# A change to a kernel

A Trainium2 kernel in Tile. Each change is traced through the code before it is run; then its result is given, and at the end why.

## The inputs

From the reference program:

~~~python
D_MODEL = 2048
BATCH = 1
SEQ = 256
DEPTH = 1
MLSTM_HEADS = 4
MLSTM_QK_DIM = 256
MLSTM_V_DIM = 512
MLSTM_QK_WIDTH = MLSTM_HEADS * MLSTM_QK_DIM
MLSTM_WIDTH = MLSTM_HEADS * MLSTM_V_DIM
CHUNK = 64
N_GATE_COLS = 4 * MLSTM_HEADS
LRU_WIDTH = D_MODEL
LRU_BLOCKS = 16
LRU_BLOCK_DIM = LRU_WIDTH // LRU_BLOCKS
LRU_C = 8.0
CONV_W = 4
CONV_LEFT = 2
N_DIR = 2
NORM_EPS = 1e-6
N_IN = 2 * MLSTM_QK_WIDTH + 3 * MLSTM_WIDTH + N_GATE_COLS + 2 * LRU_WIDTH + 2 * D_MODEL
kernel_name = "hybrid_mlstm_rglru_gated_parallel_encoder"
_drawn_inputs = setup_inputs
def setup_inputs(seed: int = 0) -> dict:
    key = jax.random.key(seed)
    ks = jax.random.split(key, 16)
    f32 = jnp.float32
    nrm = lambda k, shape, scale: jax.random.normal(k, shape, f32) * scale
    x = jax.random.normal(ks[0], (BATCH, SEQ, D_MODEL), f32)
    norm_g = 1.0 + nrm(ks[1], (DEPTH, D_MODEL), 0.02)
    w_in = nrm(ks[2], (DEPTH, D_MODEL, N_IN), D_MODEL ** -0.5)
    i_bias = nrm(ks[3], (DEPTH, 2 * MLSTM_HEADS), 0.1)
    f_bias = 3.0 + 3.0 * jax.random.uniform(ks[4], (DEPTH, 2 * MLSTM_HEADS), f32)
    b_if = jnp.concatenate([i_bias, f_bias], axis=-1)
    head_g = 1.0 + nrm(ks[5], (DEPTH, MLSTM_WIDTH), 0.02)
    conv_w = nrm(ks[6], (DEPTH, CONV_W, LRU_WIDTH), CONV_W ** -0.5)
    conv_b = nrm(ks[7], (DEPTH, LRU_WIDTH), 0.02)
    w_rg = nrm(ks[8], (DEPTH, N_DIR, 2, LRU_BLOCKS, LRU_BLOCK_DIM, LRU_BLOCK_DIM), LRU_BLOCK_DIM ** -0.5)
    b_rg = nrm(ks[9], (DEPTH, N_DIR, 2, LRU_WIDTH), 0.02)
    u = jax.random.uniform(ks[10], (DEPTH, N_DIR, LRU_WIDTH), f32, 0.9, 0.999)
    lru_lambda = jnp.log(u) - jnp.log1p(-u)
    w_branch_a = nrm(ks[11], (DEPTH, MLSTM_WIDTH, D_MODEL), MLSTM_WIDTH ** -0.5)
    w_branch_b = nrm(ks[12], (DEPTH, LRU_WIDTH, D_MODEL), LRU_WIDTH ** -0.5)
    w_out = nrm(ks[13], (DEPTH, D_MODEL, D_MODEL), D_MODEL ** -0.5)
    final_g = 1.0 + nrm(ks[14], (D_MODEL,), 0.02)
    return {"x": x, "norm_g": norm_g, "w_in": w_in, "b_if": b_if, "head_g": head_g,
            "conv_w": conv_w, "conv_b": conv_b, "w_rg": w_rg, "b_rg": b_rg,
            "lru_lambda": lru_lambda, "w_branch_a": w_branch_a, "w_branch_b": w_branch_b,
            "w_out": w_out, "final_g": final_g}
def setup_inputs(seed=0):
    import zlib
    import numpy as np
    out = dict(_drawn_inputs(seed))
    spreads = {}
    factors = {'norm_g': 4.261, 'head_g': 8.0, 'b_rg': 8.0, 'final_g': 2.783}
    for name, (base, spread) in spreads.items():
        noise = np.random.default_rng([zlib.crc32(name.encode()), seed]).standard_normal(out[name].shape)
        drawn = base * np.exp(spread * noise) if base else spread * noise
        out[name] = __import__('jax').numpy.asarray(drawn.astype(out[name].dtype))
    for name, factor in factors.items():
        out[name] = (out[name] * factor).astype(out[name].dtype)
    return out
~~~

## The kernel

This version passes the check below. Parts that the changes do not touch are left out, as marked.

~~~python
from contextlib import ExitStack
import numpy as np
import concourse.bass as bass
import concourse.tile as tile
from concourse import mybir
from concourse.masks import make_identity
from concourse._compat import with_exitstack
F32 = mybir.dt.float32
F32R = mybir.dt.float32r
AF = mybir.ActivationFunctionType
ALU = mybir.AluOpType
ACT = mybir.EngineType.Activation
P = 128
S = 256
D = 2048
KT = D // P
NB = 512
KC = 2
HP = 10000000
NH = 4
EPS = 1e-6
NEG = -1e30
S_WB, S_GB, S_GA, S_WA = [((0, 2, 4), (0, 2, 4))] * 4
S_OZ = (((4, 0), (2, 4)), ((4,), (1,)), ((4, 0), (2, 5)), ((4, 0), (0, 2)))
S_V = (((4,), (4,)), ((4,), (4,)))
S_WO = (0, 1, 2, 4)
L_WB, L_GB, L_GA, L_WA = ((0, 2, 4), (0, 2, 4)), ((0, 2, 4), (0, 2, 4)), ((0, 2, 4), (0, 2, 4)), ((0, 2, 4), (1, 3, 5))
L_WO = (0, 2, 4, 6)
LEAD = 3
H_FORMS = (4, 0)
LATE = {(st, p): (k[p], l[p]) for st, k, l in (("wb", S_WB, L_WB), ("gb", S_GB, L_GB), ("ga", S_GA, L_GA), ("wa", S_WA, L_WA))
        for p in range(2)}
LATE["wo", 0] = (S_WO, L_WO)
PLAN = (dict(Y=('c0', '', '', 'c1',),
             V=('', '', 'c2 c3', 'g0', '', '', 'g1', '', '', '', 'g2 g3',),
             O=('', '', 'e0 e1', '', '', '', 'r1', 'r0 s0',),
             X=('m0', 'm1 f0', 's1', '', 'h f1',)),
        dict(Y=('', 'c0', '', 'c1',),
             O=('', '', 'c2 g0', '', '', '', '', 'c3 g1 g2', '', 'g3', '', 'e0',),
             X=('m0', 'e1 r0 m1', '', 'r1', 's1 f0', 's0 f1', '', 'h',)))
FIRST = ('', '', 'y0', 'y1',)
PK_NORM, PK_HEAD, PK_CB, PK_CW, PK_BRG, PK_LAM = 0, 1, 2, 3, 7, 11
BLK_Q, BLK_K, BLK_V, BLK_O, BLK_Z, BLK_XB, BLK_ZB, BLK_GA, BLK_GB = 0, 2, 4, 8, 12, 16, 20, 24, 28
def f(ap):
    return ap.bitcast(F32)
@with_exitstack
def hybrid_encoder(ctx: ExitStack, tc: tile.TileContext, x, xt, pk, bif, fg, wg, wi, wr, wa, wb, wo, wq, out):
    nc = tc.nc
    pe, act, dve, pool, sp = nc.tensor, nc.scalar, nc.vector, nc.gpsimd, nc.sync
    cst = ctx.enter_context(tc.tile_pool(name="cst", bufs=1))
    slot = ctx.enter_context(tc.tile_pool(name="slot", bufs=1))
    wp = ctx.enter_context(tc.tile_pool(name="wp", bufs=1))
    hp = ctx.enter_context(tc.tile_pool(name="hp", bufs=1))
    pacc = ctx.enter_context(tc.tile_pool(name="pacc", bufs=2, space=bass.MemoryType.PSUM))
    paux = ctx.enter_context(tc.tile_pool(name="paux", bufs=1, space=bass.MemoryType.PSUM))
    uid = [0]
    def name(n):
        uid[0] += 1
        return f"{n}_{uid[0]}"
    def ct(shape, n, dt=F32):
        return cst.tile(shape, dt, tag=n, name=n)
    def sl(tag, dt=F32, cols=4096):
        return slot.tile([P, cols], dt, tag=tag, name=name("s" + tag))
    auxn = [0]
    def aux(i=None):
        if i is None:
            i = auxn[0] % 4
            auxn[0] += 1
        return paux.tile([P, NB], F32, tag=f"aux{i}", name=name("aux"))
    def acc_pair():
        t = pacc.tile([P, 2 * NB], F32, tag="acc", name=name("acc"))
        return [t[:, :NB], t[:, NB:]], t
    def urgent():
        uid[0] += 1
        return tc.high_priority(offset=HP - 30 * uid[0])
    class Cols:
        def __init__(self, tiles, width):
            self.tiles, self.width = tiles, width
        def __call__(self, a, b):
            i = a // self.width
            return self.tiles[i][:, a - i * self.width:b - i * self.width]
    queue, lanes = [], []
    last_dma, last_copy, last_sub = [None], [None], [None]
    def tick():
        if queue:
            c = queue.pop(0)
            if c is not None:
                c()
        for lane in lanes:
            for c in lane.pop(0) if lane else ():
                c()
    def drain_to(fn):
        while fn in queue:
            tick()
    def drain():
        while queue or any(lanes):
            tick()
        lanes.clear()
    first_dma = [None]
    rawn, extra = [0], [True]
    def raw_tile():
        i = rawn[0] % 7
        rawn[0] += 1
        if i < 2 and extra[0]:
            return wp.tile([P, KC * NB], F32, tag=f"sum{i}", name=name("raw"))
        return wp.tile([P, KC * NB], F32, tag="raw", name=name("raw"), bufs=5)
    sumn = [0]
    def sum_tile():
        i = sumn[0] % 3
        sumn[0] += 1
        if i < 2:
            return wp.tile([P, KC * NB], F32, tag=f"sum{i}", name=name("sum"))
        return hp.tile([P, 2 * NB], F32, tag="vhi", name=name("sum"))
    plan, at = [], [0]
    def stage(g):
        staged, kq, v, b11 = g
        with urgent():
            r1 = sum_tile()
            sp.dma_start(r1, v[:, :2 * NB])
            bh, bl = b11()
            act.copy(bh, r1[:, :NB])
            dve.tensor_sub(bl, r1[:, :NB], f(bh))
            pool.dma_start(r1, v[:, NB:3 * NB], accum_op=ALU.add)
        staged[kq] = r1, bh, bl
    def advance():
        at[0] += 1
        while plan and plan[0][0] - LEAD < at[0]:
            stage(plan.pop(0)[1])
    def load_chunk(src, dst=None, tag="w", bufs=4, parts=1, between=()):
        with urgent():
            raw = raw_tile()
            if dst is None:
                hi = wp.tile([P, KC * NB], F32R, tag=tag + "hi", name=name(tag + "hi"), bufs=bufs)
                lo = wp.tile([P, KC * NB], F32R, tag=tag + "lo", name=name(tag + "lo"), bufs=bufs)
            else:
                hi, lo = dst
            w = KC * NB // parts
            for i in range(parts):
                r = slice(i * w, (i + 1) * w)
                last_dma[0] = (act if between and i == 0 else sp).dma_start(raw[:, r], src[:, r]).ins
                if i == 0:
                    first_dma[0] = last_dma[0]
            for i in range(parts):
                r = slice(i * w, (i + 1) * w)
                if i < len(between):
                    between[i]()
                last_copy[0] = act.copy(hi[:, r], raw[:, r]).ins
                last_sub[0] = dve.tensor_sub(lo[:, r], raw[:, r], f(hi[:, r])).ins
        return hi, lo
    def block_nat(src, xhi, xlo):
        ps, _ = acc_pair()
        for kq in range(KT // KC):
            tick()
            advance()
            hi, lo = load_chunk(src[kq])
            for kk in range(KC):
                k = kq * KC + kk
                wh, wl = hi[:, kk * NB:(kk + 1) * NB], lo[:, kk * NB:(kk + 1) * NB]
                for tb in range(2):
                    o = k * S + tb * P
                    a, b = xhi(o, o + P), xlo(o, o + P)
                    pe.matmul(ps[tb], a, wh, start=(k == 0), stop=False)
                    pe.matmul(ps[tb], a, wl, start=False, stop=False)
                    pe.matmul(ps[tb], b, wh, start=False, stop=(k == KT - 1))
        return ps
    def four(v):
        return v.rearrange("p (a b) -> p a b", b=S)
    def pair(src, xhi, xlo, forms, kqs, dst, b11, epilogue, sums=None, places=None, calm=False, gsrc=None, staged={}):
        aps = []
        accs = [acc_pair()[1] for _ in range(2)]
        banks = [[v[:, :NB], v[:, NB:]] for v in accs]
        began = set()
        places = places or kqs
        rest = [kq for kq in range(KT // KC) if kq not in kqs]
        seq = [kqs[places.index(i)] if i in places else rest.pop(0) for i in range(KT // KC)]
        kl = seq[-1]
        def mm(ps, a, b, wh, wl, stop):
            pe.matmul(ps, a, wh, start=id(ps) not in began, stop=False)
            began.add(id(ps))
            pe.matmul(ps, a, wl, start=False, stop=False)
            pe.matmul(ps, b, wh, start=False, stop=stop)
        def split(hi, lo, v):
            act.copy(hi, v)
            dve.tensor_sub(lo, v, f(hi))
        def wpair():
            return [wp.tile([P, KC * NB], F32R, tag=t, name=name(t), bufs=4) for t in ("whi", "wlo")]
        def products(kq, last):
            lf, rt_ = slice(0, NB), slice(NB, 2 * NB)
            with urgent():
                if kq in staged:
                    t1, bh, bl = staged[kq]
                    r2 = raw_tile()
                    sp.dma_start(r2, gsrc[kq][:, 2 * NB:])
                    v2 = four(r2)
                    t1 = four(t1)
                    t2 = four(hp.tile([P, 2 * NB], F32, tag="vlo", name=name("t")))
                else:
                    r1, r2 = raw_tile(), raw_tile()
                    if gsrc:
                        sp.dma_start(r1, gsrc[kq][:, :2 * NB])
                        sp.dma_start(r2, gsrc[kq][:, 2 * NB:])
                    else:
                        sp.dma_start(r1, src[0][kq])
                        sp.dma_start(r2, src[1][kq])
                    bh, bl = b11()
                    split(bh, bl, r1[:, lf])
                    if sums:
                        t1, t2 = sums()
                    else:
                        t1, t2 = [four(hp.tile([P, 2 * NB], F32, tag=t, name=name("t"))) for t in ("vhi", "vlo")]
                    v1, v2 = four(r1), four(r2)
                    dve.tensor_add(t1[:, :2], v1[:, 2:], v1[:, :2])
                    dve.tensor_add(t1[:, 2:], v2[:, :2], v1[:, 2:])
                h1, l1 = wpair()
                split(four(h1), four(l1), t1)
                dve.tensor_add(t2[:, :2], t1[:, :2], v2[:, :2])
                dve.tensor_add(t2[:, 2:], v2[:, 2:], t2[:, :2])
                h2, l2 = wpair()
                split(four(h2), four(l2), t2)
                h3, l3 = wpair()
                split(h3, l3, r2)
            fm = forms[kq]
            def xb(kk, tb):
                o = (kq * KC + kk) * S + tb * P
                return xhi(o, o + P), xlo(o, o + P)
            def sf(i):
                return [v[:, i * P:(i + 1) * P] for v in fm]
            if not aps:
                aps.extend(aux(i) for i in range(4))
            p1, p5, p7, p6 = aps
            mm(p1, *xb(0, 0), bh, bl, last)
            mm(p5, *sf(0), h1[:, lf], l1[:, lf], last)
            mm(p7, *sf(2), h1[:, rt_], l1[:, rt_], last)
            mm(p6, *sf(1), h2[:, lf], l2[:, lf], last)
            mm(banks[0][1], *xb(1, 1), h2[:, rt_], l2[:, rt_], False)
            mm(banks[0][0], *xb(1, 0), h3[:, rt_], l3[:, rt_], False)
            mm(banks[1][0], *sf(3), h3[:, lf], l3[:, lf], False)
        def plain(kq, jj):
            hi, lo = load_chunk(src[jj][kq])
            for kk in range(KC):
                o = (kq * KC + kk) * S
                c = slice(kk * NB, (kk + 1) * NB)
                for tb in range(2):
                    mm(banks[jj][tb], xhi(o + tb * P, o + tb * P + P), xlo(o + tb * P, o + tb * P + P),
                       hi[:, c], lo[:, c], kq == kl and kk == KC - 1)
        last = max(places)
        for i, kq in enumerate(seq[:last + 1]):
            if gsrc:
                advance()
            if kq in kqs:
                products(kq, i == last)
            else:
                for jj in range(2):
                    if lanes or not aps:
                        tick()
                    plain(kq, jj)
        p1, p5, p7, p6 = aps
        if not dst:
            dst.extend(hp.tile([P, 2 * NB], F32, tag=t, name=name(t)) for t in ("to", "zz"))
        (d11, d21), (d12, d22) = [(v[:, :NB], v[:, NB:]) for v in dst]
        with urgent():
            act.copy(d11, p1)
            dve.tensor_add(d12, p6, d11)
            dve.tensor_add(d21, p7, d12)
            dve.tensor_sub(d12, p5, d12)
            dve.tensor_sub(d22, p5, d21)
        for jj in range(2):
            for kq in seq[last + 1:]:
                tick()
                plain(kq, jj)
            with urgent():
                dve.tensor_add(dst[jj], dst[jj], accs[jj])
                if not calm:
                    epilogue(jj)
            if calm:
                epilogue(jj)
    def halves(t, i):
        return t[:, i * 1024:i * 1024 + NB], t[:, i * 1024 + NB:(i + 1) * 1024]
    def make_form(fm, full=None, parts=None, temp=None):
        u = xp.rearrange("p a b -> p (a b)") if temp is None else temp
        if full is None:
            full = u[:, NB:2 * NB]
            hi, lo = parts
            v = full if len(hi.shape) == 2 else full.rearrange("p (k s) -> p k s", s=S)
            dve.tensor_add(v, f(hi), f(lo))
        a11, a21, a12, a22 = [full[:, i * P:(i + 1) * P] for i in range(4)]
        s1, s2, s3, s4 = [u[:, i * P:(i + 1) * P] for i in range(4)]
        dve.tensor_sub(s1, a21, a22)
        dve.tensor_sub(s2, s1, a11)
        dve.tensor_sub(s3, a11, a21)
        dve.tensor_add(s4, a12, s2)
        act.copy(fm[0], u[:, :NB])
        dve.tensor_sub(fm[1], u[:, :NB], f(fm[0]))
    def block_first(src, xhi, xlo, pre=()):
        ps, _ = acc_pair()
        for kq in range(KT // KC):
# ... lines 297 to 310 left out
        return ps
    def half_tr(src, half, after=None, turn=False):
        ps, both = acc_pair()
        for kq in range(4):
# ... lines 315 to 328 left out
    def fold(dst, both):
        t = hp.tile([P, NB], F32, tag="fold", name=name("fold"), bufs=1)
        t3 = t.rearrange("p (m s) -> p m s", m=2)
        with urgent():
            act.copy(t3, both[:, :, 1, :])
            d3 = dst if len(dst.shape) == 3 else dst.rearrange("p (m s) -> p m s", m=2)
            dve.tensor_add(d3, both[:, :, 0, :], t3)
        return dst
    def evac_split(dst_hi, dst_lo, ps):
        with urgent():
            act.copy(dst_hi, ps)
            dve.tensor_sub(dst_lo, ps, f(dst_hi))
# ... lines 341 to 346 left out
        for _ in range(11):
# ... lines 348 to 350 left out
    def hhi(a, b):
        return hl_t[:, a + a // S * S:a + a // S * S + b - a]
    def hlo(a, b):
        return hl_t[:, a + a // S * S + S:a + a // S * S + S + b - a]
# ... lines 355 to 357 left out
    def x_norm(k):
        with urgent():
            g = ng_[:, k:k + 1]
            v = xs[:, k * S:(k + 1) * S]
            act.mul(hhi(k * S, (k + 1) * S), v, g)
            dve.scalar_tensor_tensor(out=hlo(k * S, (k + 1) * S), in0=v, scalar=g,
                                     in1=f(hhi(k * S, (k + 1) * S)), op0=ALU.mult, op1=ALU.subtract)
    def x_piece(i):
        r = slice(i * 2 * S, (i + 1) * 2 * S)
        with urgent():
            sp.dma_start(xs[:, r], xt[:, r])
            x_norm(2 * i)
            x_norm(2 * i + 1)
# ... lines 371 to 375 left out
    def x_first():
        with urgent(), tc.issue_after(first_dma[0]):
            act.copy(wu, wu)
        x_norm(0)
    def x_second():
        with urgent():
            act.copy(xs[:1, 4 * S:4 * S + 1], wu[:1, :])
        x_norm(1)
# ... lines 384 to 386 left out
        pre.append(load_chunk(wi[BLK_Q][i], parts=3 - i))
# ... lines 388 to 391 left out
    def et(shape):
        n = int(np.prod(shape[1:]))
        o = eoff[0]
        eoff[0] += n
        v = est[:shape[0], o:o + n]
        if len(shape) == 3:
            v = v.rearrange("p (a b) -> p a b", b=shape[2])
        return v
    ident = ct([P, P], "ident")
# ... lines 401 to 424 left out
    rt = hp.tile([P, 2 * NB], F32R, tag="vhi", name="rt")
    st_ = hp.tile([P, 2 * NB], F32R, tag="vlo", name="st_")
# ... lines 427 to 436 left out
    NS = 48
# ... lines 438 to 442 left out
    RECT = {(0, 0): (0, P), (0, 1): (0, S), (1, 0): (0, S), (1, 1): (P, S)}
    gst = {}
    def wtv(dh, tb):
        if not wt_:
            wt_.append(sl("A"))
        return wt_[0][:, (dh * 2 + tb) * S:(dh * 2 + tb + 1) * S]
    diag = et([P, S])
    def r_load(i):
        tb, hf = i // 2, i % 2
        v = xn[:, i * 1024:(i + 1) * 1024]
        with tc.issue_after(last_dma[0]):
            sp.dma_start(v, x[tb * P:(tb + 1) * P, hf * 1024:(hf + 1) * 1024])
        act.activation(v, v, AF.Square, accum_out=ssq[:, tb, hf:hf + 1])
    def r_sum():
        for tb in range(2):
            dve.tensor_scalar(rstd[:, tb:tb + 1], ssq[:, tb, 0:1], ssq[:, tb, 1:2], 1.0 / D,
                              op0=ALU.add, op1=ALU.mult)
        dve.tensor_scalar_add(rstd, rstd, EPS)
        for tb in range(2):
            pool.tensor_tensor(rstd[:, tb:tb + 1], rstd[:, tb:tb + 1], mhalf, op=ALU.pow)
            dve.tensor_scalar_mul(diag[:, tb * P:(tb + 1) * P], ident, rstd[:, tb:tb + 1])
        dve.tensor_scalar_mul(rq, rstd, 1.0 / 16.0)
    def r_row():
        ps = aux()
        pe.matmul(ps[:, :S], ones, diag, start=True, stop=True)
        dve.tensor_copy(rbc, ps[:, :S])
    hn = []
    def x_scale(i):
        if i == 0:
            hn.append(sl("B"))
        for k in range(4 * i, 4 * i + 4):
            r = slice(k * S, (k + 1) * S)
            dve.scalar_tensor_tensor(out=hn[0][:, r], in0=xs[:, r], scalar=ng_[:, k:k + 1], in1=rbc,
                                     op0=ALU.mult, op1=ALU.mult)
    def h_renew(i):
        h4 = hl_t[:, i * 8 * S:(i + 1) * 8 * S].rearrange("p (k q s) -> p k q s", q=2, s=S)
        v = hn[0][:, i * 4 * S:(i + 1) * 4 * S].rearrange("p (k s) -> p k s", s=S)
        with urgent():
            act.copy(h4[:, :, 0, :], v)
            dve.tensor_sub(h4[:, :, 1, :], v, f(h4[:, :, 0, :]))
# ... lines 483 to 497 left out
        for tb in range(2):
# ... lines 499 to 532 left out
    def g_rows():
        aps = aux()
        for tb in range(2):
            pe.transpose(aps[:, tb * P:(tb + 1) * P], an[:, tb, :], ident)
        dve.tensor_copy(ar, aps[:, :S])
        dve.tensor_tensor_scan(mr[0:32, :], ar[0:32, :], ar[0:32, :], 0.0, op0=ALU.max, op1=ALU.max)
        dve.tensor_tensor_scan(mr[32:64, ::-1], ar[32:64, ::-1], ar[32:64, ::-1], 0.0, op0=ALU.max, op1=ALU.max)
        act.copy(arh, ar)
        dve.tensor_sub(arl, ar, f(arh))
    def g_max():
        mps = aux()
        for tb in range(2):
            pe.transpose(mps[:, tb * P:(tb + 1) * P], mr[:, tb * P:(tb + 1) * P], ident)
        mpv = mps[:, :2 * P].rearrange("p (t d r) -> p t d r", t=2, d=4)[:, :, 0:2, 0:4]
        dve.tensor_scalar_mul(negM.rearrange("p t (d c) -> p t d c", d=2), mpv, -1.0)
        dve.tensor_add(em, negM, gst["cum"])
        act.activation(em, em, AF.Exp)
# ... lines 550 to 572 left out
    def qk_block(blk, key, i, pre=()):
        ps = block_first(wi[blk], hhi, hlo, pre) if pre else None
        for m in range(2):
# ... lines 576 to 578 left out
            else:
                v = hp.tile([P, 2 * NB], F32, tag="to" if m == 0 else "zz", name=name("kt"))[:, :NB]
# ... lines 581 to 591 left out
    def s_mul(h):
        i, o = h // 2, (h % 2) * NB
        ps = aux()
        for tb in range(2):
# ... lines 596 to 604 left out
        den = hp.tile([P, 2, 2], F32, tag="den", name=name("den"), bufs=2)
# ... lines 606 to 612 left out
        rd = hp.tile([P, 2, 2], F32, tag="rd", name=name("rd"), bufs=2)
# ... lines 614 to 617 left out
        for tb in range(2):
# ... lines 619 to 625 left out
    def s_tr(h):
        pt = aux()
        for tb in range(2):
            full = 1 if tb == 0 else 0
            wf = wtv(full * 4 + h, tb)
            for sb in range(2):
                pe.transpose(pt[:, sb * S + tb * P:sb * S + (tb + 1) * P], wf[:, sb * P:(sb + 1) * P], ident)
        o = h * NB
        evac_split(pthi[:, o:o + NB], ptlo[:, o:o + NB], pt)
# ... lines 635 to 644 left out
        def taps(i):
            both = half_tr(wi[BLK_XB + j], i, h_renew if j == 0 and i == 1 else None)
            if j == 0 and i == 1:
                drain()
                rg["hs"] = sl("E")
            v = xp[:, 2 * i:2 * i + 2, 2:S + 2]
            fold(v, both)
            if j == 0:
                with urgent():
                    dve.tensor_mul(v, v, rbc2)
# ... lines 655 to 659 left out
        def conv(n):
            c = 4 * j + n
            r = slice(n * S, (n + 1) * S)
            v = xc[:, r]
            act.activation(v, xp[:, n, 0:S], AF.Identity, scale=pks[:, PK_CW, c:c + 1], bias=pks[:, PK_CB, c:c + 1])
            for t in range(1, 4):
                dve.scalar_tensor_tensor(out=v, in0=xp[:, n, t:t + S], scalar=pks[:, PK_CW + t, c:c + 1], in1=v,
                                         op0=ALU.mult, op1=ALU.add)
            act.copy(xh[:, r], v)
            dve.tensor_sub(xl[:, r], v, f(xh[:, r]))
        hv = rg["hs"][:, j * 1024:(j + 1) * 1024]
        av, iv, tv = {}, {}, {0: hv}
        st = {}
# ... lines 673 to 688 left out
        def gates(d, half):
            if half == 0:
                st["w"] = load_chunk(wr[j, d])
                av[d], iv[d] = [sl(f"C{2 * d + i}", F32, 1024) for i in range(2)]
                if d:
                    tv[d] = sl("D3", F32, 1024)
            unit(d, 2 * half)
            unit(d, 2 * half + 1)
            if half:
                dve.tensor_mul(iv[d], iv[d], xc)
        def decay(d):
            with tc.issue_after(st["a"]), tc.issue_after(last_copy[0]):
                for n in range(4):
                    r = slice(n * S, (n + 1) * S)
                    dc = d * KT + 4 * j + n
                    i = act.activation(av[d][:, r], av[d][:, r], AF.Exp, scale=c8[:, dc:dc + 1])
            st["a"] = i.ins
        def root(d):
            with tc.issue_after(st["a"]), tc.issue_after(last_copy[0]):
                st["a"] = act.activation(tv[d], tv[d], AF.Sqrt).ins
        def scan(d):
            with tc.issue_after(last_sub[0]):
                dve.scalar_tensor_tensor(out=tv[d], in0=av[d], scalar=1.0, in1=tv[d], op0=ALU.add, op1=ALU.mult)
                dve.tensor_mul(tv[d], tv[d], iv[d])
                for n in range(4):
                    r = slice(n * S, (n + 1) * S)
                    if d == 0:
                        dve.tensor_tensor_scan(hv[:, r], av[d][:, r], tv[d][:, r], 0.0, op0=ALU.mult, op1=ALU.add)
                    else:
                        dve.tensor_tensor_scan(iv[d][:, r][:, ::-1], av[d][:, r][:, ::-1], tv[d][:, r][:, ::-1], 0.0,
                                               op0=ALU.mult, op1=ALU.add)
        def both_ways():
            with tc.issue_after(last_sub[0]):
                dve.tensor_add(hv, hv, iv[1])
# ... lines 723 to 743 left out
    def h_parts(kq):
        h4 = hl_t[:, kq * 4 * S:(kq + 1) * 4 * S].rearrange("p (k q s) -> p k q s", q=2, s=S)
        return [h4[:, :, q, :] for q in range(2)]
    def forms_h(kq):
        make_form(hf[kq], parts=h_parts(kq), temp=rg["hs"][:, 3072:])
    def b11_head(h):
        if h < 3:
            return yas["l"][:, 2048:2560], yas["l"][:, 2560:3072]
        return pthi[:, :NB], ptlo[:, :NB]
    def sums_head(h):
        if h % 2 == 0:
            return lambda: (xp[:, :, 2:S + 2], four(hp.tile([P, 2 * NB], F32, tag="zz", name=name("t"))))
    def values(h):
# ... lines 757 to 761 left out
        dst = []
        def epi(jj):
            if jj:
                v = yas["h"][:, 3072:], yas["l"][:, 3072:]
            else:
                v = [hp.tile([P, 2 * NB], F32R, tag=t, name=name(t)) for t in ("vhi", "vlo")]
            vals[h + jj] = v
            act.copy(v[0], dst[jj])
            dve.tensor_sub(v[1], dst[jj], f(v[0]))
        kqs, places = S_V[h // 2]
# ... lines 772 to 774 left out
    def head(h):
        vhi, vlo = vals[h]
        yah, yal = yas["h"], yas["l"]
        def epi_oz(jj):
            to, zz = dst
            if jj == 0:
                act.activation(to, to, AF.Sigmoid)
            else:
                act.activation(zz, zz, AF.Silu)
                dve.tensor_mul(zz, zz, to)
        dst = []
        kqs, places = S_OZ[h]
# ... lines 787 to 789 left out
        sq = hp.tile([P, 2], F32, tag="sq", name=name("sq"), bufs=2)
# ... lines 791 to 833 left out
    def form(x, kq, i, **kw):
        fslot[x, kq] = halves(fm_t[0], i)
        make_form(fslot[x, kq], **kw)
    def h_form(kq, i):
        form("h", kq, i, parts=h_parts(kq))
    def ya_form(kq, i):
        form("a", kq, i, parts=[t(kq * NB, (kq + 1) * NB) for t in (yah, yal)])
    def forms(x):
        return {kq: v for (n, kq), v in fslot.items() if n == x}
    for kq, v in hf.items():
# ... lines 844 to 848 left out
    for j in range(4):
        for i in range(2):
            both = half_tr(wi[BLK_ZB + j], i)
            if i == 0:
                zt = hp.tile([P, 2 * NB], F32, tag="zz" if j else "vhi", name=name("zt"))
                sg = hp.tile([P, 2 * NB], F32, tag="to" if j else "vlo", name=name("sg"))
# ... lines 855 to 865 left out
        for kq in (2 * j, 2 * j + 1):
# ... lines 867 to 872 left out
    def b11():
        nb11[0] += 1
        v = hp.tile([P, 2 * NB], F32R, tag=("to", "zz")[nb11[0] % 2], name=name("b11"))
        return v[:, :NB], v[:, NB:]
    extra[0] = False
    late, n = {}, 0
    for w, (st, p) in enumerate(LATE):
        kqs, places = LATE[st, p]
        staged, gsrc = {}, {}
        for kq in kqs:
            gsrc[kq] = wq[n]
            n += 1
        for place, kq in sorted(zip(places, kqs)):
            if w or place:
                plan.append((w * 8 + place + (8 if st == "wo" else 0), (staged, kq, gsrc[kq], b11)))
        late[st, p] = dict(gsrc=gsrc, staged=staged)
    sgb = sl("E")
    sgv = [sgb[:, j * 1024:(j + 1) * 1024] for j in range(4)]
    for p in range(2):
        pair((wb[2 * p], wb[2 * p + 1]), ybh, ybl, forms("b"), S_WB[p], sgv[2 * p:2 * p + 2], b11, lambda jj: None, None, L_WB[p], **late["wb", p])
    for fn in early[1:]:
        fn()
    for p in range(2):
        gb = [sl(f"D{2 * p + i}", F32, 1024) for i in range(2)]
        def epi_gb(jj, p=p, gb=gb):
            act.activation(gb[jj], gb[jj], AF.Sigmoid)
            dve.tensor_mul(sgv[2 * p + jj], sgv[2 * p + jj], gb[jj])
        pair((wi[BLK_GB + 2 * p], wi[BLK_GB + 2 * p + 1]), hhi, hlo, forms("h"), S_GB[p], gb, b11, epi_gb, None, L_GB[p], **late["gb", p])
    ga = []
    for p in range(2):
        ga += [sl(f"C{2 * p + i}", F32, 1024) for i in range(2)]
        def epi_ga(jj, p=p):
            act.activation(ga[2 * p + jj], ga[2 * p + jj], AF.Sigmoid)
        pair((wi[BLK_GA + 2 * p], wi[BLK_GA + 2 * p + 1]), hhi, hlo, forms("h"), S_GA[p], ga[2 * p:], b11, epi_ga, None, L_GA[p], **late["ga", p])
    for i, kq in enumerate(k_ya[1:]):
        ya_form(kq, 1 + i)
    m_t = sl("HL", F32R, 8192)
    mh, ml = Cols([m_t[:, :4096]], 4096), Cols([m_t[:, 4096:]], 4096)
    for p in range(2):
        wd = [sl(f"D{2 * p + i}", F32, 1024) for i in range(2)]
        def fin_m(j, half):
            pt = aux()
            for i in range(2):
                m = half * 2 + i
                for tb in range(2):
                    pe.transpose(pt[:, i * S + tb * P:i * S + (tb + 1) * P],
                                 ga[j][:, tb * NB + m * P:tb * NB + (m + 1) * P], ident)
            o = j * 1024 + half * NB
            evac_split(mh(o, o + NB), ml(o, o + NB), pt)
        def epi_wa(jj, p=p, wd=wd):
            j = 2 * p + jj
            dve.tensor_mul(ga[j], ga[j], wd[jj])
            dve.tensor_add(ga[j], ga[j], sgv[j])
            if jj:
                queue.extend([None] * (1 - p))
                queue.extend([lambda i=i, h=h: fin_m(i, h) for i in (2 * p, 2 * p + 1) for h in range(2)])
        pair((wa[2 * p], wa[2 * p + 1]), yah, yal, forms("a"), S_WA[p], wd, b11, epi_wa, None, L_WA[p], calm=True, **late["wa", p])
    y = sl("A")
    fgt = sl("PT")
# ... lines 932 to 937 left out
    ys = ct([P, 4], "ys")
    def out_piece(tb, a, b, col, ps, last=False):
        v = y[:, tb * D + a:tb * D + b]
        q = sqs[:, tb * NB:tb * NB + b - a]
        dve.tensor_add(v, v, ps)
        if last:
            s_, t_ = ys[:, tb:tb + 1], ys[:, 2 + tb:3 + tb]
            dve.reduce_sum(t_, yss[:, tb, :], axis=mybir.AxisListType.X)
            dve.scalar_tensor_tensor(out=q, in0=v, scalar=1.0 / D, in1=v, op0=ALU.mult, op1=ALU.mult,
                                     accum_out=yss[:, tb, 4:5])
            act.activation(s_, yss[:, tb, 4:5], AF.Sqrt, bias=t_)
            dve.reciprocal(s_, s_)
        else:
            act.activation(q, v, AF.Square, scale=D ** -0.5, accum_out=yss[:, tb, col:col + 1])
            dve.tensor_mul(v, v, fgs[:, a:b])
    ps = block_nat(wo[2], mh, ml)
    for tb in range(2):
        out_piece(tb, 2 * NB, 3 * NB, 2, ps[tb])
    et_ = sl("E", F32R)
    mf_ = {kq: halves(et_, i) for i, kq in enumerate(S_WO)}
    for kq in S_WO:
        make_form(mf_[kq], parts=[t(kq * NB, (kq + 1) * NB) for t in (mh, ml)])
    dst = [sl(f"D{jj}", F32, 1024) for jj in range(2)]
    def epi_wo(jj):
        for tb in range(2):
            out_piece(tb, jj * NB, (jj + 1) * NB, jj, dst[jj][:, tb * NB:(tb + 1) * NB])
    pair((wo[0], wo[1]), mh, ml, mf_, S_WO, dst, b11, epi_wo, None, L_WO, **late["wo", 0])
    lw = sl("B", F32R)
    ch = []
    for kq in range(8):
        if kq < 4:
            ch.append(load_chunk(wo[3][kq], dst=[sl(f"C{kq}", F32R, 1024), lw[:, kq * 1024:(kq + 1) * 1024]]))
        else:
            ch.append(load_chunk(wo[3][kq]))
    for tb, a, b, col in ((0, 0, NB, 3), (1, 0, S, 3), (1, S, NB, 4)):
        ps = aux()[:, :b - a]
        for k in range(KT):
            hi, lo = ch[k // KC]
            c = (k % KC) * NB
# ... lines 977 to 995 left out
def _chunks(w):
    n = w.shape[1] // NB
    return np.ascontiguousarray(
        w.reshape(KT // KC, KC, P, n, NB).transpose(3, 0, 2, 1, 4).reshape(n, KT // KC, P, KC * NB))
def _pairs(c, j, kqs, n=1):
    for kq in kqs:
        u, v = c[j, kq].copy(), c[j + n, kq].copy()
        c[j, kq] = np.concatenate([u[:, :NB], v[:, :NB]], axis=1)
        c[j + n, kq] = np.concatenate([v[:, NB:], u[:, NB:]], axis=1)
def _halves(w):
    n = w.shape[1] // NB
    return np.ascontiguousarray(
        w.reshape(4, 4, P, n, 2, S).transpose(3, 4, 0, 2, 1, 5).reshape(n, 8, P, 4 * S))
def kernel(**inputs):
# ... lines 1010 to 1014 left out
    for lo, hi, a0 in ((BLK_Q + 1, BLK_V, 512), (BLK_XB, BLK_GA, 8208)):
        wi[lo:hi] = _halves(w_in[:, a0:a0 + (hi - lo) * NB])
    wa, wb, wo = (_chunks(a[n][0]) for n in ("w_branch_a", "w_branch_b", "w_out"))
    wq = []
    for (st, p), (kqs, _) in LATE.items():
        c, j = {"wb": (wb, 0), "gb": (wi, BLK_GB), "ga": (wi, BLK_GA), "wa": (wa, 0), "wo": (wo, 0)}[st]
        for kq in kqs:
# ... lines 1022 to 1046 left out
    args = [nc.dram_tensor(n, v.shape, mybir.dt.from_np(v.dtype), kind="ExternalInput").ap()
            for n, v in arrays.items()]
    args.append(nc.dram_tensor("out", (S, D), F32, kind="ExternalOutput").ap())
# ... lines 1050 to 1054 left out
~~~

## The check

Each version is built for the chip and then run in the instruction-level simulator with its race detector on. The run must end, and the outputs must be finite and agree with the reference within bounds. A version can fail by a data race, a semaphore race, a deadlock, NaN or inf, wrong values, a read of memory that it has not written, or a refusal by the build. The simulator fills memory that was never written with NaN and refuses most reads of bytes that still belong to an earlier tile. Tile gives a tile its slot at its first write; tiles of one tag take their slots in the order in which the code first writes them, while other ready work may be reordered; a deadlock over slots is found when the kernel is built.

## Change 1, to the kernel above

~~~diff
--- before.py
+++ after.py
@@ -1,4 +1,4 @@
-from contextlib import ExitStack
+from contextlib import ExitStack, contextmanager
 import numpy as np
 import concourse.bass as bass
 import concourse.tile as tile
@@ -26,11 +26,12 @@
 S_WO = (0, 1, 2, 4)
 L_WB, L_GB, L_GA, L_WA = ((0, 2, 4), (0, 2, 4)), ((0, 2, 4), (0, 2, 4)), ((0, 2, 4), (0, 2, 4)), ((0, 2, 4), (1, 3, 5))
 L_WO = (0, 2, 4, 6)
-LEAD = 3
 H_FORMS = (4, 0)
 LATE = {(st, p): (k[p], l[p]) for st, k, l in (("wb", S_WB, L_WB), ("gb", S_GB, L_GB), ("ga", S_GA, L_GA), ("wa", S_WA, L_WA))
         for p in range(2)}
 LATE["wo", 0] = (S_WO, L_WO)
+STEP = 0.2267
+E_SPLIT, E_RAW, E_SUM, E_B11, E_B11D, E_OUT, E_NEXT = 6.0, 14.0, 26.0, 15.0, 7.0, 0.3, 0.7
 PLAN = (dict(Y=('c0', '', '', 'c1',),
              V=('', '', 'c2 c3', 'g0', '', '', 'g1', '', '', '', 'g2 g3',),
              O=('', '', 'e0 e1', '', '', '', 'r1', 'r0 s0',),
@@ -79,6 +80,20 @@
         def __call__(self, a, b):
             i = a // self.width
             return self.tiles[i][:, a - i * self.width:b - i * self.width]
+    now, ranks = [None], []
+    traced = nc.cur_bb.bb.instructions
+    @contextmanager
+    def rank(t):
+        n = len(traced)
+        yield
+        if now[0] is not None:
+            ranks.extend([(now[0] + t, n + i, v) for i, v in enumerate(traced[n:])])
+    def order():
+        for e in (nc.vector.engine, nc.scalar.engine, nc.sync.engine, nc.gpsimd.engine, nc.tensor.engine):
+            row = [v for _, _, v in sorted((r for r in ranks if r[2].engine == e), key=lambda r: r[:2])]
+            for a, b in zip(row, row[1:]):
+                tc.add_manual_dep(b, a.name, mybir.DependencyInfo(mybir.DependencyClass.NoSync,
+                                                                  mybir.DependencyReason.DATA), reason="order")
     queue, lanes = [], []
     last_dma, last_copy, last_sub = [None], [None], [None]
     def tick():
@@ -97,35 +112,6 @@
             tick()
         lanes.clear()
     first_dma = [None]
-    rawn, extra = [0], [True]
-    def raw_tile():
-        i = rawn[0] % 7
-        rawn[0] += 1
-        if i < 2 and extra[0]:
-            return wp.tile([P, KC * NB], F32, tag=f"sum{i}", name=name("raw"))
-        return wp.tile([P, KC * NB], F32, tag="raw", name=name("raw"), bufs=5)
-    sumn = [0]
-    def sum_tile():
-        i = sumn[0] % 3
-        sumn[0] += 1
-        if i < 2:
-            return wp.tile([P, KC * NB], F32, tag=f"sum{i}", name=name("sum"))
-        return hp.tile([P, 2 * NB], F32, tag="vhi", name=name("sum"))
-    plan, at = [], [0]
-    def stage(g):
-        staged, kq, v, b11 = g
-        with urgent():
-            r1 = sum_tile()
-            sp.dma_start(r1, v[:, :2 * NB])
-            bh, bl = b11()
-            act.copy(bh, r1[:, :NB])
-            dve.tensor_sub(bl, r1[:, :NB], f(bh))
-            pool.dma_start(r1, v[:, NB:3 * NB], accum_op=ALU.add)
-        staged[kq] = r1, bh, bl
-    def advance():
-        at[0] += 1
-        while plan and plan[0][0] - LEAD < at[0]:
-            stage(plan.pop(0)[1])
     def load_chunk(src, dst=None, tag="w", bufs=4, parts=1, between=()):
         with urgent():
             raw = raw_tile()
@@ -135,23 +121,24 @@
             else:
                 hi, lo = dst
             w = KC * NB // parts
-            for i in range(parts):
-                r = slice(i * w, (i + 1) * w)
-                last_dma[0] = (act if between and i == 0 else sp).dma_start(raw[:, r], src[:, r]).ins
-                if i == 0:
-                    first_dma[0] = last_dma[0]
-            for i in range(parts):
-                r = slice(i * w, (i + 1) * w)
-                if i < len(between):
-                    between[i]()
-                last_copy[0] = act.copy(hi[:, r], raw[:, r]).ins
-                last_sub[0] = dve.tensor_sub(lo[:, r], raw[:, r], f(hi[:, r])).ins
+            with rank(-E_RAW):
+                for i in range(parts):
+                    r = slice(i * w, (i + 1) * w)
+                    last_dma[0] = (act if between and i == 0 else sp).dma_start(raw[:, r], src[:, r]).ins
+                    if i == 0:
+                        first_dma[0] = last_dma[0]
+            with rank(-E_SPLIT):
+                for i in range(parts):
+                    r = slice(i * w, (i + 1) * w)
+                    if i < len(between):
+                        between[i]()
+                    last_copy[0] = act.copy(hi[:, r], raw[:, r]).ins
+                    last_sub[0] = dve.tensor_sub(lo[:, r], raw[:, r], f(hi[:, r])).ins
         return hi, lo
     def block_nat(src, xhi, xlo):
         ps, _ = acc_pair()
         for kq in range(KT // KC):
             tick()
-            advance()
             hi, lo = load_chunk(src[kq])
             for kk in range(KC):
                 k = kq * KC + kk
@@ -159,13 +146,38 @@
                 for tb in range(2):
                     o = k * S + tb * P
                     a, b = xhi(o, o + P), xlo(o, o + P)
-                    pe.matmul(ps[tb], a, wh, start=(k == 0), stop=False)
-                    pe.matmul(ps[tb], a, wl, start=False, stop=False)
-                    pe.matmul(ps[tb], b, wh, start=False, stop=(k == KT - 1))
+                    with rank(0):
+                        pe.matmul(ps[tb], a, wh, start=(k == 0), stop=False)
+                        pe.matmul(ps[tb], a, wl, start=False, stop=False)
+                        pe.matmul(ps[tb], b, wh, start=False, stop=(k == KT - 1))
+                    now[0] += 3 * STEP
         return ps
     def four(v):
         return v.rearrange("p (a b) -> p a b", b=S)
-    def pair(src, xhi, xlo, forms, kqs, dst, b11, epilogue, sums=None, places=None, calm=False, gsrc=None, staged={}):
+    def split(hi, lo, v):
+        act.copy(hi, v)
+        dve.tensor_sub(lo, v, f(hi))
+    rawn, late = [0], [False]
+    def raw_tile(n=6):
+        return wp.tile([P, KC * NB], F32, tag="raw", name=name("raw"), bufs=n)
+    sumn = [0]
+    def sum_tile():
+        i = sumn[0] % 3
+        sumn[0] += 1
+        if i < 2:
+            return wp.tile([P, KC * NB], F32, tag=f"sum{i}", name=name("sum"))
+        return hp.tile([P, 2 * NB], F32, tag="vhi", name=name("sum"))
+    def stage(staged, kq, v, b11, t):
+        with urgent():
+            r1 = sum_tile()
+            with rank(t - E_SUM):
+                sp.dma_start(r1, v[:, :2 * NB])
+            bh, bl = b11()
+            with rank(t - E_B11):
+                split(bh, bl, r1[:, :NB])
+                pool.dma_start(r1, v[:, NB:3 * NB], accum_op=ALU.add)
+        staged[kq] = r1, bh, bl
+    def pair(src, xhi, xlo, forms, kqs, dst, b11, epilogue, sums=None, places=None, calm=False, gsrc=None, staged=None):
         aps = []
         accs = [acc_pair()[1] for _ in range(2)]
         banks = [[v[:, :NB], v[:, NB:]] for v in accs]
@@ -175,50 +187,53 @@
         seq = [kqs[places.index(i)] if i in places else rest.pop(0) for i in range(KT // KC)]
         kl = seq[-1]
         def mm(ps, a, b, wh, wl, stop):
-            pe.matmul(ps, a, wh, start=id(ps) not in began, stop=False)
-            began.add(id(ps))
-            pe.matmul(ps, a, wl, start=False, stop=False)
-            pe.matmul(ps, b, wh, start=False, stop=stop)
-        def split(hi, lo, v):
-            act.copy(hi, v)
-            dve.tensor_sub(lo, v, f(hi))
+            with rank(0):
+                pe.matmul(ps, a, wh, start=id(ps) not in began, stop=False)
+                began.add(id(ps))
+                pe.matmul(ps, a, wl, start=False, stop=False)
+                pe.matmul(ps, b, wh, start=False, stop=stop)
+            if now[0] is not None:
+                now[0] += 3 * STEP
         def wpair():
             return [wp.tile([P, KC * NB], F32R, tag=t, name=name(t), bufs=4) for t in ("whi", "wlo")]
         def products(kq, last):
             lf, rt_ = slice(0, NB), slice(NB, 2 * NB)
             with urgent():
-                if kq in staged:
-                    t1, bh, bl = staged[kq]
+                if gsrc and kq in staged:
+                    r1, bh, bl = staged[kq]
                     r2 = raw_tile()
-                    sp.dma_start(r2, gsrc[kq][:, 2 * NB:])
-                    v2 = four(r2)
-                    t1 = four(t1)
+                    with rank(-E_RAW):
+                        sp.dma_start(r2, gsrc[kq][:, 2 * NB:])
+                    v2, t1 = four(r2), four(r1)
                     t2 = four(hp.tile([P, 2 * NB], F32, tag="vlo", name=name("t")))
                 else:
                     r1, r2 = raw_tile(), raw_tile()
-                    if gsrc:
-                        sp.dma_start(r1, gsrc[kq][:, :2 * NB])
-                        sp.dma_start(r2, gsrc[kq][:, 2 * NB:])
-                    else:
-                        sp.dma_start(r1, src[0][kq])
-                        sp.dma_start(r2, src[1][kq])
+                    a, b = (gsrc[kq][:, :2 * NB], gsrc[kq][:, 2 * NB:]) if gsrc else (src[0][kq], src[1][kq])
+                    with rank(-E_RAW):
+                        sp.dma_start(r1, a)
+                        sp.dma_start(r2, b)
                     bh, bl = b11()
-                    split(bh, bl, r1[:, lf])
+                    with rank(-E_SPLIT):
+                        split(bh, bl, r1[:, lf])
                     if sums:
                         t1, t2 = sums()
                     else:
                         t1, t2 = [four(hp.tile([P, 2 * NB], F32, tag=t, name=name("t"))) for t in ("vhi", "vlo")]
                     v1, v2 = four(r1), four(r2)
-                    dve.tensor_add(t1[:, :2], v1[:, 2:], v1[:, :2])
-                    dve.tensor_add(t1[:, 2:], v2[:, :2], v1[:, 2:])
+                    with rank(-E_SPLIT):
+                        dve.tensor_add(t1[:, :2], v1[:, 2:], v1[:, :2])
+                        dve.tensor_add(t1[:, 2:], v2[:, :2], v1[:, 2:])
                 h1, l1 = wpair()
-                split(four(h1), four(l1), t1)
-                dve.tensor_add(t2[:, :2], t1[:, :2], v2[:, :2])
-                dve.tensor_add(t2[:, 2:], v2[:, 2:], t2[:, :2])
+                with rank(-E_SPLIT):
+                    split(four(h1), four(l1), t1)
+                    dve.tensor_add(t2[:, :2], t1[:, :2], v2[:, :2])
+                    dve.tensor_add(t2[:, 2:], v2[:, 2:], t2[:, :2])
                 h2, l2 = wpair()
-                split(four(h2), four(l2), t2)
+                with rank(-E_SPLIT + 3 * STEP):
+                    split(four(h2), four(l2), t2)
                 h3, l3 = wpair()
-                split(h3, l3, r2)
+                with rank(-E_SPLIT + 6 * STEP):
+                    split(h3, l3, r2)
             fm = forms[kq]
             def xb(kk, tb):
                 o = (kq * KC + kk) * S + tb * P
@@ -245,8 +260,6 @@
                        hi[:, c], lo[:, c], kq == kl and kk == KC - 1)
         last = max(places)
         for i, kq in enumerate(seq[:last + 1]):
-            if gsrc:
-                advance()
             if kq in kqs:
                 products(kq, i == last)
             else:
@@ -259,21 +272,29 @@
             dst.extend(hp.tile([P, 2 * NB], F32, tag=t, name=name(t)) for t in ("to", "zz"))
         (d11, d21), (d12, d22) = [(v[:, :NB], v[:, NB:]) for v in dst]
         with urgent():
-            act.copy(d11, p1)
-            dve.tensor_add(d12, p6, d11)
-            dve.tensor_add(d21, p7, d12)
-            dve.tensor_sub(d12, p5, d12)
-            dve.tensor_sub(d22, p5, d21)
+            with rank(E_OUT):
+                act.copy(d11, p1)
+            with rank(E_OUT + E_NEXT):
+                dve.tensor_add(d12, p6, d11)
+            with rank(E_OUT + 2 * E_NEXT):
+                dve.tensor_add(d21, p7, d12)
+            with rank(E_OUT + 3 * E_NEXT):
+                dve.tensor_sub(d12, p5, d12)
+            with rank(E_OUT + 4 * E_NEXT):
+                dve.tensor_sub(d22, p5, d21)
         for jj in range(2):
             for kq in seq[last + 1:]:
                 tick()
                 plain(kq, jj)
             with urgent():
-                dve.tensor_add(dst[jj], dst[jj], accs[jj])
-                if not calm:
+                with rank(E_OUT):
+                    dve.tensor_add(dst[jj], dst[jj], accs[jj])
+                with rank(E_OUT + 1.5):
+                    if not calm:
+                        epilogue(jj)
+            if calm:
+                with rank(E_OUT + 1.5):
                     epilogue(jj)
-            if calm:
-                epilogue(jj)
     def halves(t, i):
         return t[:, i * 1024:i * 1024 + NB], t[:, i * 1024 + NB:(i + 1) * 1024]
     def make_form(fm, full=None, parts=None, temp=None):
@@ -874,7 +895,7 @@
         nb11[0] += 1
         v = hp.tile([P, 2 * NB], F32R, tag=("to", "zz")[nb11[0] % 2], name=name("b11"))
         return v[:, :NB], v[:, NB:]
-    extra[0] = False
+    now[0] = 0.0
     late, n = {}, 0
     for w, (st, p) in enumerate(LATE):
         kqs, places = LATE[st, p]
@@ -882,16 +903,14 @@
         for kq in kqs:
             gsrc[kq] = wq[n]
             n += 1
-        for place, kq in sorted(zip(places, kqs)):
-            if w or place:
-                plan.append((w * 8 + place + (8 if st == "wo" else 0), (staged, kq, gsrc[kq], b11)))
         late[st, p] = dict(gsrc=gsrc, staged=staged)
     sgb = sl("E")
     sgv = [sgb[:, j * 1024:(j + 1) * 1024] for j in range(4)]
     for p in range(2):
         pair((wb[2 * p], wb[2 * p + 1]), ybh, ybl, forms("b"), S_WB[p], sgv[2 * p:2 * p + 2], b11, lambda jj: None, None, L_WB[p], **late["wb", p])
     for fn in early[1:]:
-        fn()
+        with rank(0):
+            fn()
     for p in range(2):
         gb = [sl(f"D{2 * p + i}", F32, 1024) for i in range(2)]
         def epi_gb(jj, p=p, gb=gb):
@@ -905,7 +924,8 @@
             act.activation(ga[2 * p + jj], ga[2 * p + jj], AF.Sigmoid)
         pair((wi[BLK_GA + 2 * p], wi[BLK_GA + 2 * p + 1]), hhi, hlo, forms("h"), S_GA[p], ga[2 * p:], b11, epi_ga, None, L_GA[p], **late["ga", p])
     for i, kq in enumerate(k_ya[1:]):
-        ya_form(kq, 1 + i)
+        with rank(0):
+            ya_form(kq, 1 + i)
     m_t = sl("HL", F32R, 8192)
     mh, ml = Cols([m_t[:, :4096]], 4096), Cols([m_t[:, 4096:]], 4096)
     for p in range(2):
@@ -915,10 +935,13 @@
             for i in range(2):
                 m = half * 2 + i
                 for tb in range(2):
-                    pe.transpose(pt[:, i * S + tb * P:i * S + (tb + 1) * P],
-                                 ga[j][:, tb * NB + m * P:tb * NB + (m + 1) * P], ident)
+                    with rank(0):
+                        pe.transpose(pt[:, i * S + tb * P:i * S + (tb + 1) * P],
+                                     ga[j][:, tb * NB + m * P:tb * NB + (m + 1) * P], ident)
+            now[0] += 2 * STEP
             o = j * 1024 + half * NB
-            evac_split(mh(o, o + NB), ml(o, o + NB), pt)
+            with rank(E_OUT):
+                evac_split(mh(o, o + NB), ml(o, o + NB), pt)
         def epi_wa(jj, p=p, wd=wd):
             j = 2 * p + jj
             dve.tensor_mul(ga[j], ga[j], wd[jj])
@@ -952,16 +975,20 @@
             dve.tensor_mul(v, v, fgs[:, a:b])
     ps = block_nat(wo[2], mh, ml)
     for tb in range(2):
-        out_piece(tb, 2 * NB, 3 * NB, 2, ps[tb])
+        with rank(E_OUT):
+            out_piece(tb, 2 * NB, 3 * NB, 2, ps[tb])
     et_ = sl("E", F32R)
     mf_ = {kq: halves(et_, i) for i, kq in enumerate(S_WO)}
     for kq in S_WO:
-        make_form(mf_[kq], parts=[t(kq * NB, (kq + 1) * NB) for t in (mh, ml)])
+        with rank(-2.0):
+            make_form(mf_[kq], parts=[t(kq * NB, (kq + 1) * NB) for t in (mh, ml)])
     dst = [sl(f"D{jj}", F32, 1024) for jj in range(2)]
     def epi_wo(jj):
         for tb in range(2):
             out_piece(tb, jj * NB, (jj + 1) * NB, jj, dst[jj][:, tb * NB:(tb + 1) * NB])
     pair((wo[0], wo[1]), mh, ml, mf_, S_WO, dst, b11, epi_wo, None, L_WO, **late["wo", 0])
+    order()
+    now[0] = None
     lw = sl("B", F32R)
     ch = []
     for kq in range(8):
~~~

### Trace

1. The hunks, in order.
- Import and constants: `LEAD` goes; `STEP`, `E_SPLIT`, `E_RAW`, `E_OUT`, `E_NEXT` and others arrive.
- `rank` and `order`: record traced instructions with a time, sort per engine, and chain neighbours with NoSync edges.
- The old `raw_tile`, `stage`, `plan`, `advance` are removed. `raw` now has 6 buffers, and `sum0`/`sum1` are no longer used by raw tiles.
- `load_chunk`, `block_nat`, `mm`, `products`: the same instructions, ranked, and `now` moves by `3 * STEP` per triple of matmuls.
- `stage` is rewritten, and the `plan.append` loop is deleted.
- `pair` tail: the five combining instructions are ranked 0.7 apart; the add of `accs[jj]` is at `E_OUT`, and the epilogue is 1.5 later.
- Late section: `now[0] = 0.0`, ranks on forms, `fin_m` and `out_piece`, then `order()` and `now[0] = None` after the `wo` pair.

2. Do the new names resolve? `raw_tile` and `split` are defined after `load_chunk`, but in the same function and before its first printed call. `late` is a list first and a dict later, with no printed reader between. `staged=None` is guarded by `gsrc and kq in staged`. This closes.

3. Is a staged tile read without being filled? No printed line calls `stage`, so each `staged` stays `{}` and `products` takes the else branch. There r1 holds columns 0 and 1 of the four blocks and r2 holds columns 2 and 3. `t1[:, :2]` becomes column 1 + column 0, and `t1[:, 2:]` becomes column 2 + column 1. The accumulating DMA formed `v[:, :2NB] + v[:, NB:3NB]`, the same pair of sums. Values agree. The accumulating DMA and its waits disappear together.

4. Does `now` ever meet None in an addition? `mm` guards it. `block_nat` is printed only after `now[0] = 0.0`. `fin_m` adds unguarded; its calls come through `tick`. For p=0 the queue is one None and four calls; the p=1 pair has L=(1,3,5), so two ticks before the first product and four at the end, six in all. For p=1 four calls meet eight ticks in `block_nat`. All are done before `now[0] = None`. This closes.

5. Do the raw and weight slots fit the imposed order? A plain chunk lasts 4 × 3 × 0.2267 = 2.7204, and a product 7 × 0.6801 = 4.7607. DMAs are ranked at T−14 and splits at T−6, both rising with code order. In a pair that begins with a product, weight tile 4 belongs to the second plain load at T+7.48; its split ranks at T+1.48 and needs tile 0, read by the p5 and p7 matmuls of the product at T. The previous pair's accumulator release ranks at T+0.3, before that split. No inversion there.

6. Does `fin_m` invert? In the p=1 `wa` pair the transposes rank about T+2.72 or later and need `epi_wa`'s results, ranked T+1.8 at the latest. The split of tile 5 ranks about T+4.65, after that epilogue; tile 4's split at T+1.26 needs only tile 0's matmuls, which precede the transposes. This closes.

7. Do `make_form` calls at −2.0 invert? After `block_nat` they rank T−2 while `out_piece` ranks T+0.3. The forms read `mh`/`ml`, evacuated by the end of the first four chunks, well before T−2. Slot `E` is freed by `epi_wa` adds much earlier. This closes for the printed operands; where `sqs` and `yss` live is left out.

8. Does the combining chain keep program order? Let T be `now` after the last product. The ranks are: `act.copy(d11, p1)` at T+0.3; d12 at T+1.0; d21 at T+1.7; second d12 at T+2.4; `dve.tensor_sub(d22, p5, d21)` at T+0.3+4×0.7 = T+3.1. Then `for kq in seq[last + 1:]` runs plain chunks for jj=0, and `dve.tensor_add(dst[jj], dst[jj], accs[jj])` ranks 0.3 after them.
- `wb`, `gb`, `ga` and the first `wa`: places (0,2,4), last=4, three chunks: 8.1612+0.3 = T+8.46. After 3.1.
- Second `wa`: places (1,3,5), last=5, two chunks: at least 5.4408+0.3 = T+5.74. After 3.1.
- `wo`: `L_WO = (0, 2, 4, 6)`, last=6, `seq[7:]` has one chunk: 2.7204+0.3 = T+3.0204. This is before 3.1.

9. Can something push `now` further in `wo`? Only a `tick` that runs `fin_m` would; step 4 shows the queue already empty, and the printed code leaves nothing else in it. So the `wo` add of jj=0 sorts before d22.

10. Do the two instructions depend on each other? `(d11, d21), (d12, d22)` come from `dst`, so d21 is `dst[0][:, NB:]`. The d22 subtract reads d21, and the jj=0 add then overwrites all of `dst[0]` in place. The add must follow the subtract, a write-after-read that Tile records from the traced order. Both are on `dve`, both are in `ranks`, and `order()` runs after this pair. The sorted row places the add first, and the chain `tc.add_manual_dep(b, a.name, ...)` makes d22 follow it, directly or through neighbours. The epilogue's first instructions, at T+4.52, come later and do not alter this.

11. Could the sort tie or the `n + i` key save it? Times differ by 0.0796, far above rounding, so the index is not consulted. NoSync drops a semaphore, but the edge still constrains scheduling: neither instruction becomes ready. The add waits for d22 through the data, and d22 waits for the add through the chain.

12. Weighing. Slots, values and names close. The inversion in the `wo` pair is fixed by constants and occurs on every schedule. The forecast is a cycle found at build, a deadlock. The remaining doubt is whether `traced` is a live list, since an empty `ranks` would leave no edges.

Verdict before the run: it deadlocks (chance of passing: 9 in 100).

### Result

The version deadlocked.

~~~text
DeadlockException: Deadlock detected!
Tile aux_2037_9013 (needed by I-9014, InstMatmult from kernel.py::1007) is waiting for a slot of tag 'aux1' of pool 'paux' (bufs=1); all of that tag's slots are held by aux_1932_8526.
If the tiles on a line above must be live at the same time, raise bufs= for their tag or give some of them another tag.
  line 1077, in kernel: with tile.TileContext(nc, schedule_with_timeline_sim=True) as tc:
~~~

## Trying a fix

Steps 8 to 10 found this fault. The held `aux_1932_8526` on `aux1` fits the `wo` pair's `p5`, whose last reader is the d22 subtract at T+3.1, chained behind the add at T+3.0204. The subtract must rank before that add; moving it alone leaves other ranks untouched.

~~~diff
--- before.py
+++ after.py
@@ -281,5 +281,5 @@
             with rank(E_OUT + 3 * E_NEXT):
                 dve.tensor_sub(d12, p5, d12)
-            with rank(E_OUT + 4 * E_NEXT):
+            with rank(E_OUT + 3 * E_NEXT):
                 dve.tensor_sub(d22, p5, d21)
         for jj in range(2):
~~~

The subtract now ranks at T+2.4, after d21 at T+1.7, and the trace index puts it after the second d12. The `wo` add stays at T+3.0204, so chain and data agree and `aux1` is released. Later `wo` epilogues rise in code order. No slot or byte count changes. The remaining risk is a wait or value fault that only the simulator would show, since the build stopped before it. Chance of passing: 85 in 100.

The patched version passed the check.

The run confirms that ranking the subtract with the second d12 is enough to free `aux1`, and it shows no fault hidden behind the first; the patched version was not run on a chip. The patch cures the fault: the order stays, and only the separate place of d22 is given up. The cure still rests on constants: T+2.4 against T+3.0204 would invert again with a larger `E_NEXT` or a smaller `STEP`. No other printed place needs the same mend.

## Why change 1 failed

A manual order must not contradict a data dependency. The rule comes from the code: `order()` chains neighbours by rank alone, while the dependency between the subtract and the in-place add through `d21` is recorded from the traced order. The kernel before the change had the same two lines but no `order()`, so only the data dependency bound them.

On a chip. The build stops while the instructions are being ordered, so no program exists and nothing reaches a chip.

The trace in hindsight. The forecast of a deadlock was right, by the real cause. Steps 8 and 10 decided it, and both recount correctly. Step 6 has a false number, without effect on the verdict: "tile 4's split at T+1.26"; the product starts at 5.4408 + 0.4534 = 5.8942, and 5.8942 − 6 + 1.3602 = 1.2544, so T+1.25. The two runs settle step 12's doubt: with an empty `ranks` the patch would have changed nothing, so `traced` is a live list. Step 7 rested partly on left-out lines for `sqs` and `yss`, and said so; the patched version passed with those ranks as they were. The message shows the starved `aux1` slot rather than the pair; the trace did not predict that symptom.

To carry over. When a change imposes a per-engine order from estimated times, compute the ranks of each dependent pair for every constant the loop takes, above all the case with the fewest instructions between them, here the single chunk after place 6.
